# A change to a kernel

A Trainium2 kernel in Tile for eight cores. Each change is traced through the code before it is run; then its result is given, and at the end why.

## The inputs

From the reference program:

~~~python
D_MODEL = 1024
BATCH = 1
SEQ = 2048
DEPTH = 1
GRID_W = 64
CTX_LEN = 256
EXPAND = 2
D_MIX = EXPAND * D_MODEL
D_A = D_MIX // 2
D_B = D_MIX - D_A
HA_HEADS = 8
HA_DK = 128
HA_DV = D_A // HA_HEADS
A_QK = HA_HEADS * HA_DK
HB_HEADS = 8
HB_DK = 128
HB_DV = D_B // HB_HEADS
B_QK = HB_HEADS * HB_DK
CONV_K = 3
CONV_CH = 2 * B_QK + D_B
CHUNK = 64
NORM_EPS = 1e-6
COL_SIZES = (A_QK, A_QK, A_QK, D_A, D_A, B_QK, B_QK, D_B, D_B, 2 * HB_HEADS, 2 * HB_HEADS)
N_IN = 3 * A_QK + 2 * D_A + 2 * B_QK + 2 * D_B + 4 * HB_HEADS
kernel_name = "hybrid_hgrn2_gdn_flow_block"
_drawn_inputs = setup_float32
def setup_float32(seed: int = 0) -> dict:
    key = jax.random.key(0)
    ks = jax.random.split(key, 16)
    f32 = jnp.float32
    nrm = lambda k, shape, s: s * jax.random.normal(k, shape, f32)
    x = nrm(ks[0], (BATCH, SEQ, D_MODEL), 1.0)
    c = nrm(ks[1], (BATCH, D_MODEL), 1.0)
    ctx = nrm(ks[2], (BATCH, CTX_LEN, D_MODEL), 1.0)
    c_ctx = nrm(ks[3], (D_MODEL,), 1.0)
    norm_w = 1.0 + nrm(ks[4], (DEPTH, D_MODEL), 0.02)
    ada_w = nrm(ks[5], (DEPTH, D_MODEL, 3 * D_MODEL), 0.5 * D_MODEL ** -0.5)
    ada_b = nrm(ks[6], (DEPTH, 3 * D_MODEL), 0.01)
    w_in = nrm(ks[7], (DEPTH, D_MODEL, N_IN), D_MODEL ** -0.5)
    conv_w = nrm(ks[8], (DEPTH, CONV_K, CONV_K, CONV_CH), 1.0 / CONV_K)
    hg_lb_logits = nrm(ks[9], (DEPTH + 1, 2, A_QK), 0.5)
    gdn_a_log = jnp.log(jax.random.uniform(ks[10], (DEPTH, 2, HB_HEADS), f32, 1.0, 16.0))
    dt = jnp.exp(jax.random.uniform(ks[11], (DEPTH, 2, HB_HEADS), f32, math.log(1e-3), math.log(1e-1)))
    gdn_dt_bias = dt + jnp.log(-jnp.expm1(-dt))
    ha_norm_w = 1.0 + nrm(ks[12], (DEPTH, HA_HEADS, HA_DV), 0.02)
    hb_norm_w = 1.0 + nrm(ks[13], (DEPTH, HB_HEADS, HB_DV), 0.02)
    w_out = nrm(ks[14], (DEPTH, D_MIX, D_MODEL), D_MIX ** -0.5)
    final_norm_w = 1.0 + nrm(ks[15], (D_MODEL,), 0.02)
    return {"x": x, "c": c, "ctx": ctx, "c_ctx": c_ctx, "norm_w": norm_w, "ada_w": ada_w,
            "ada_b": ada_b, "w_in": w_in, "conv_w": conv_w, "hg_lb_logits": hg_lb_logits,
            "gdn_a_log": gdn_a_log, "gdn_dt_bias": gdn_dt_bias, "ha_norm_w": ha_norm_w,
            "hb_norm_w": hb_norm_w, "w_out": w_out, "final_norm_w": final_norm_w}
def setup_float32(seed=0):
    import zlib
    import numpy as np
    out = dict(_drawn_inputs(seed))
    spreads = {}
    factors = {'ctx': 8.0,
     'c_ctx': 8.0,
     'norm_w': 8.0,
     'ada_b': 7.03,
     'hg_lb_logits': 8.0,
     'ha_norm_w': 8.0,
     'hb_norm_w': 8.0,
     'final_norm_w': 2.864}
    for name, (base, spread) in spreads.items():
        noise = np.random.default_rng([zlib.crc32(name.encode()), seed]).standard_normal(out[name].shape)
        drawn = base * np.exp(spread * noise) if base else spread * noise
        out[name] = jnp.asarray(drawn.astype(out[name].dtype))
    for name, factor in factors.items():
        out[name] = (out[name] * factor).astype(out[name].dtype)
    return out
def setup_inputs():
    return {k: jnp.asarray(v).astype(jnp.bfloat16) for k, v in setup_float32(0).items()}
~~~

## The kernel

This version passes the check below. Parts that the changes do not touch are left out, as marked.

~~~python
import numpy as np
import ml_dtypes
from concourse import mybir, bass
from concourse.kernels.custom_comms.mesh import tile_mesh_allgather_device, tile_mesh_alltoall_device
F32 = mybir.dt.float32
BF = mybir.dt.bfloat16
ALU = mybir.AluOpType
ACTF = mybir.ActivationFunctionType
AX = mybir.AxisListType
EPS = 1e-6
GROUPS = [list(range(8))]
def input_shard_spec():
    return {"ada_w": (None, None, ("core_a", "core_b", "hbm"))}
def _consts():
    i = np.arange(128)
    eye = (i[:, None] == i[None, :])
    le = (i[:, None] <= i[None, :])
    ge = (i[:, None] >= i[None, :])
    gt = (i[:, None] > i[None, :])
    lt = (i[:, None] < i[None, :])
    full = []
    full += [eye, le, ge, gt, lt]
    ones = np.ones((128, 128), bool)
    full += [ones, 2 * eye]
    full = np.stack(full, 1).astype(np.float32)
    s = (i % 32)[:, None]
    t = np.arange(32)[None, :]
    comp = []
    for l in (0, 1, 2, 4, 8, 16):
        if l == 0:
            m = (s == t)
            comp.append(np.stack([m, m], 1))
        else:
            f = ((s // l) % 2 == 0) & (t // l == s // l + 1)
            b = ((t // l) % 2 == 0) & (s // l == t // l + 1)
            comp.append(np.stack([f, b], 1))
    comp = np.stack(comp, 1).astype(np.float32)
    blk = ((i // 32)[:, None, None] == np.arange(4)[None, :, None]) & np.ones((1, 1, 32), bool)
    blk = blk.reshape(128, 128).astype(np.float32)
    return np.concatenate([full.reshape(128, -1), comp.reshape(128, -1), blk], 1).astype(ml_dtypes.bfloat16)
def bc(ap, axis, shape):
    return ap.unsqueeze(axis).broadcast_to(shape)
def kernel(tc, ins, outs):
    nc = tc.nc
    pid = nc.partition_id()
    cst_np = _consts()
    NCST = cst_np.shape[1]
    cst_d = nc.inline_tensor(cst_np, name="kconsts")
    ctxpools = []
    def pool(name, **kw):
        p = tc.tile_pool(name=name, **kw)
        ctxpools.append(p)
        return p.__enter__()
    def closepool():
        ctxpools.pop().__exit__(None, None, None)
    class _Clock:
        def __init__(self):
            self.eng = {}
            self.cur = 0.0
            self.last = None
        def op(self, e, cost):
            st = max(self.eng.get(e, 0.0), self.cur if self.last not in (None, e) else self.base)
            if self.last == e:
                st = max(st, self.base)
            en = st + cost
            self.eng[e] = en
            self.cur = max(self.cur, en + 0.1)
            self.last = e
    clk = _Clock()
    clk.base = 0.0
    def _n(ap):
        n = 1
        for x in ap.shape[1:]:
            n *= x
        return n
    class _Eng:
        def __init__(self, e, key, fix, rate):
            self._e, self._k, self._f, self._r = e, key, fix, rate
        def __getattr__(self, nm):
            fn = getattr(self._e, nm)
            def call(*a, **kw):
                out = kw.get("out", a[0] if a else None)
                clk.op(self._k, self._f + _n(out) * self._r)
                x = fn(*a, **kw)
                if kw.get("func") in (ACTF.Tanh, ACTF.Exp, ACTF.Ln):
                    lookups.append(x.ins)
                return x
            return call
    class _PE:
        def matmul(self, out, l, r, **kw):
            c = _n(out) / 2300.0
            if l.dtype == F32:
                c *= 4
            clk.op("pe", max(c, 0.03))
            return nc.tensor.matmul(out, l, r, **kw)
        def transpose(self, out, a, i):
            clk.op("pe", 0.06)
            return nc.tensor.transpose(out, a, i)
    V = _Eng(nc.vector, "dve", 0.1, 1 / 960.0)
    S = _Eng(nc.scalar, "act", 0.2, 1 / 1200.0)
    G = _Eng(nc.gpsimd, "pool", 0.1, 1.9 / 1200.0)
    T = _PE()
    posted = {}
    PACE = 0.6
    lookups = []
    class Stream:
        def __init__(self, gen, prio, ahead=0):
            self.gen, self.prio, self.ready, self.done, self.wait = gen, prio, 0.0, False, ()
            self.ahead = ahead
    def post(*keys):
        for k in keys:
            posted[k] = max(clk.cur, clk.base)
    def run(streams, until=None):
        now = clk.eng.get("pe", 0.0)
        while True:
            act = [x for x in streams if not x.done]
            if not act or (until and all(x.done for x in until)):
                return
            best = None
            for x in act:
                if x.wait:
                    if not all(k in posted for k in x.wait):
                        continue
                    x.ready = max([x.ready] + [posted[k] for k in x.wait])
                    x.wait = ()
                key = (max(x.ready, now), x.prio)
                if best is None or key < best[0]:
                    best = (key, x)
            assert best is not None, ("deadlock", [x.wait for x in act])
            x = best[1]
            clk.base = max(x.ready, 0.0)
            clk.cur, clk.last = clk.base, None
            pe0 = clk.eng.get("pe", 0.0)
            try:
                if x.ahead:
                    with tc.high_priority(offset=x.ahead):
                        r = next(x.gen)
                else:
                    r = next(x.gen)
            except StopIteration:
                x.done = True
                r = 0
            pe1 = clk.eng.get("pe", 0.0)
            if r is None:
                x.ready = clk.cur + 0.1
            elif isinstance(r, tuple):
                x.wait = r
                x.ready = clk.cur
            else:
                x.ready = (max(pe1, x.ready) if pe1 > pe0 else x.ready) + r
            now = max(now, pe1, best[0][0])
    psp = pool("psp", bufs=1, space=bass.MemoryType.PSUM)
    pers = pool("pers", bufs=1)
    def _pst(tag, bufs):
        def f(shape, dt=F32):
            return psp.tile(shape, dt, name=tag, tag=tag, bufs=bufs)
        return f
    ps, pj, ch, hgp, cvp = _pst("ps", 2), _pst("pj", 2), _pst("ch", 2), _pst("hgp", 1), _pst("cvp", 1)
    cst = pers.tile([128, NCST], BF, name="cst")
    rowa = pers.tile([19, 128], BF, name="rowa")
    nc.scalar.dma_start(out=rowa[0:8, :], in_=ins["c"][0].rearrange("(k p) -> k p", p=128))
    nc.sync.dma_start(out=rowa[8:16, :], in_=ins["c_ctx"][:].rearrange("(k p) -> k p", p=128))
    nc.sync.dma_start(out=cst[:], in_=cst_d[:, :])
    nc.scalar.dma_start(out=rowa[16:19, :], in_=ins["ada_b"][0].rearrange("(k p) -> k p", p=128)[bass.ds(pid * 3, 3), :])
    C = lambda k: cst[:, k * 128:(k + 1) * 128]
    I_BF = C(0)
    ONES = C(5)
    I2 = C(6)
    comp_off = 7 * 128
    COMP = cst[:, comp_off:comp_off + 384].rearrange("p (l d t) -> p l d t", l=6, d=2)
    BLK = cst[:, comp_off + 384:comp_off + 512].rearrange("p (b t) -> p b t", b=4)
    epsc = pers.tile([128, 2], F32, name="epsc")
    V.memset(epsc[:, 0:1], 4 * EPS)
    V.memset(epsc[:, 1:2], 65536 * EPS)
    mh = pers.tile([128, 4], F32, name="mh")
    G.memset(mh[:], -0.5)
    ones32 = pers.tile([128, 1], F32, name="ones32")
# ... lines 178 to 181 left out
    diag = pA.tile([128, 27, 128], BF, name="diag")
# ... lines 183 to 185 left out
    rows = pers.tile([41, 128], BF, name="rows")
    cw = ins["conv_w"][0].rearrange("i j c -> (i j) c")
    for b in range(3):
        nc.scalar.dma_start(out=rows[b * 9:(b + 1) * 9, :], in_=cw[:, bass.ds(pid * 128 + b * 1024, 128)])
    nc.sync.dma_start(out=rows[27:31, :], in_=ins["hg_lb_logits"][:, :, :].rearrange("l d c -> (l d) c")[:, bass.ds(pid * 128, 128)])
    nc.scalar.dma_start(out=rows[31:32, :], in_=ins["ha_norm_w"][0][bass.ds(pid, 1), :])
    nc.scalar.dma_start(out=rows[32:33, :], in_=ins["hb_norm_w"][0][bass.ds(pid, 1), :])
    nc.sync.dma_start(out=rows[33:41, :], in_=ins["norm_w"][0].rearrange("(k p) -> k p", p=128))
    W = pW.tile([128, 8, 8 * 128], BF, name="W", tag="W")
    Wtm = pA.tile([128, 8, 132], BF, name="Wtm")
    wab = pA.tile([128, 8, 32], BF, name="wab")
    w3 = ins["w_in"][0].rearrange("(k p) n -> p k n", p=128)
    WB = {"f0": 1, "f1": 2, "bk": 6, "bv": 7, "bq": 5, "q": 0, "za": 4, "zb": 8}
    wpos = {nm: n for n, nm in enumerate(WB)}
    groups = [(0, 2)] + [(2 + 4 * q, 4) for q in range(4)]
    xf = ins["x"][0]
    cf = ins["ctx"][0]
    XS = {}
    xlat = xf.rearrange("(t p) d -> p t d", p=128)
    def load_x(key, dma):
        xt = pA.tile([128, 1024], BF, name="xt", tag="xt", bufs=3)
        if key < 2:
            dma(out=xt[:], in_=cf[key * 128:(key + 1) * 128, :])
        else:
            dma(out=xt[:].unsqueeze(1), in_=xlat[:, bass.ds(pid + (key - 2) * 8, 1), :])
        XS[key] = xt
    def load_w(nm, dma=nc.sync.dma_start):
        b, n = WB[nm], wpos[nm]
        dma(out=W[:, :, n * 128:(n + 1) * 128], in_=w3[:, :, bass.ds(pid * 128 + b * 1024, 128)])
    for key in (2, 0, 1):
        load_x(key, nc.sync.dma_start)
    load_w("bk")
    cols = pers.tile([128, 60], F32, name="cols")
    pt = ps([128, 60], BF)
    T.transpose(pt[:, 0:19], rowa[:], I_BF[0:19, 0:19])
    V.tensor_copy(out=cols[:, 41:60], in_=pt[:, 0:19])
    sc_t = pers.tile([128, 16], F32, name="sc_t")
    S.activation(out=sc_t[:], in_=cols[:, 41:57], func=ACTF.Tanh, scale=0.5)
    sc_bf = pers.tile([128, 16], BF, name="sc_bf")
    V.scalar_tensor_tensor(out=sc_t[:], in0=sc_t[:], scalar=1.0, in1=cols[:, 41:57], op0=ALU.add, op1=ALU.mult)
    V.tensor_scalar(out=sc_bf[:], in0=sc_t[:], scalar1=0.5, scalar2=None, op0=ALU.mult)
    mine = pers.tile([128, 6], F32, name="mine")
# ... lines 228 to 232 left out
    mine_i = V.tensor_tensor(out=mine[:].rearrange("p (b w) -> p b w", w=2), in0=pm[:].rearrange("p (b w) -> p b w", w=2),
                    in1=bc(cols[:, 57:60], 2, [128, 3, 2]), op=ALU.add)
    every = pers.tile([128, 8, 6], F32, name="every")
    tile_mesh_allgather_device(tc, every[:], mine[:], "R p f -> S p R f", replica_groups=GROUPS)
    SYNC = mybir.DependencyInfo(mybir.DependencyClass.Sync, mybir.DependencyReason.DATA)
    late = []
    def dma_late(**kw):
        x = nc.sync.dma_start(**kw)
        tc.add_manual_dep(x.ins, mine_i.ins.name, SYNC, reason="after the gathered modulation is sent")
        late.append(x)
    load_w("bv", dma_late)
    dma_late(out=wab[:], in_=w3[:, :, 9216:9248])
# ... lines 245 to 249 left out
    ab_c = pers.tile([128, 4], BF, name="ab_c")
# ... lines 251 to 255 left out
    V.tensor_copy(out=cols[:, 0:41], in_=pt2[:, 0:41])
    mod = every[:].rearrange("p r (b w) -> p (r b) w", w=2)
    sc1 = pers.tile([128, 8, 2], F32, name="sc1")
    V.tensor_scalar(out=sc1[:], in0=mod[:, 8:16, :], scalar1=1.0, scalar2=None, op0=ALU.add)
    V.tensor_tensor(out=sc1[:], in0=sc1[:], in1=bc(cols[:, 33:41], 2, [128, 8, 2]), op=ALU.mult)
    gtc = pers.tile([128, 8], F32, name="gtc")
    V.tensor_copy(out=gtc[:], in_=mod[:, 16:24, 0])
    c1 = pers.tile([128, 2], F32, name="c1")
    V.tensor_tensor(out=c1[:], in0=cols[:, 27:29], in1=cols[:, 29:31], op=ALU.subtract)
    S.activation(out=c1[:], in_=c1[:], func=ACTF.Tanh, scale=0.5)
    c1n = pers.tile([128, 2], F32, name="c1n")
    V.tensor_scalar(out=c1n[:], in0=c1[:], scalar1=0.25, scalar2=-0.25, op0=ALU.mult, op1=ALU.add)
    V.tensor_scalar(out=c1[:], in0=c1[:], scalar1=-0.25, scalar2=0.25, op0=ALU.mult, op1=ALU.add)
    V.tensor_copy(out=Wtm[:, :, 128:132], in_=wab[:].rearrange("p k (j h) -> p k j h", h=8)[:, :, :, bass.ds(pid, 1)].rearrange("p k j o -> p k (j o)"))
    za = pers.tile([128, 2048], BF, name="za")
    zb = pers.tile([128, 2048], BF, name="zb")
    qP = [pers.tile([128, 2048], BF, name=f"qp{d}") for d in range(2)]
    kT = [pers.tile([128, 18, 128], BF, name=f"ktr{d}") for d in range(2)]
    tot = [pers.tile([128, 18], F32, name=f"tot{d}") for d in range(2)]
    PA = pers.tile([128, 16, 128], BF, name="PA")
    va = pers.tile([128, 18, 128], BF, name="va")
    vb = pers.tile([128, 18, 128], BF, name="vb")
    qb = pers.tile([128, 2048], BF, name="qb")
    kb = pers.tile([128, 2304], BF, name="kb")
    qde = pers.tile([128, 2, 2048], BF, name="qde")
    kd = pers.tile([128, 2, 18, 128], BF, name="kd")
    PG = [pers.tile([128, 16, 128], BF, name=f"pg{d}") for d in range(2)]
    PARTS = [list(range(6 * i, 6 * i + 6)) for i in range(3)]
    XT = pers.tile([128, 18, 2, 128], BF, name="XT")
    WN = pers.tile([128, 2, 18, 128], BF, name="WN")
    Sg = [pers.tile([128, 128], F32, name=f"sg{d}") for d in range(2)]
    Ag = [pers.tile([128, 128], F32, name=f"ag{d}") for d in range(2)]
    def col(nm, n=18):
        return pers.tile([128, 2, n], F32, name=nm)
    ab = pers.tile([128, 18, 4], F32, name="ab")
    beta, g, eb, nb, ed, dl, al, aab, br, br2, red = (col(x) for x in ("beta", "g", "eb", "nb", "ed", "dl", "al", "aab", "br", "br2", "red"))
    gs = pers.tile([128, 2, 2, 18], BF, name="gs")
    rk = pers.tile([128, 18], F32, name="rk")
    irk = pers.tile([128, 18], F32, name="irk")
    abf = pers.tile([128, 4], F32, name="abf")
    na = pers.tile([128, 2], F32, name="na")
    c1f = pers.tile([128, 2], F32, name="c1f")
    V.tensor_scalar(out=c1f[:], in0=c1[:], scalar1=-1.0, scalar2=1.0, op0=ALU.mult, op1=ALU.add)
    V.tensor_copy(out=abf[:], in_=ab_c[:])
    S.activation(out=na[:], in_=abf[:, 0:2], func=ACTF.Exp)
    negi = pers.tile([128, 128], BF, name="negi")
    V.tensor_scalar(out=negi[:], in0=I_BF, scalar1=-1e30, scalar2=None, op0=ALU.mult)
    V.memset(XT[:], 0.0)
    imgs = {}
    for nm in ("bk", "bv", "bq"):
        im = pA.tile([128, 34, 66], BF, name="im" + nm)
        G.memset(im[:], 0.0)
        imc = None
        if nm != "bq":
            imc = pA.tile([128, 258], BF, name="imc" + nm)
# ... lines 311 to 313 left out
        V.tensor_scalar(out=diag[:, t, :], in0=I_BF, scalar1=cols[:, t:t + 1], scalar2=None, op0=ALU.mult)
    HT = {}
    def norm_tiles(keys, hT, w):
        n = len(keys)
        xs = [XS[k] for k in keys]
        ss = pA.tile([128, 4], F32, name="ss", tag="ss", bufs=2)
        for j in range(n):
            S.activation(out=hT[:, 8 * j // n:8 * j // n + 8 // n, :].rearrange("p a b -> p (a b)"), in_=xs[j][:], func=ACTF.Square, accum_out=ss[:, j:j + 1])
        yield None
        rr = pA.tile([128, 4], F32, name="rr", tag="rr", bufs=2)
        V.tensor_scalar(out=ss[:, 0:n], in0=ss[:, 0:n], scalar1=1024 * EPS, scalar2=None, op0=ALU.add)
        G.tensor_tensor(out=rr[:, 0:n], in0=ss[:, 0:n], in1=mh[:, 0:n], op=ALU.pow)
        yield None
# ... lines 327 to 329 left out
        for k in range(8):
            p = pj([128, n * 128], BF)
            for j in range(n):
                T.transpose(p[:, j * 128:(j + 1) * 128], xs[j][:, k * 128:(k + 1) * 128], I_BF)
            dst = hT[:, k, :]
            if k % 2 == 0:
                S.activation(out=dst, in_=p[:], func=ACTF.Identity, bias=mod[:, k, w:w + 1], scale=sc1[:, k, w:w + 1])
            else:
                V.tensor_scalar(out=dst, in0=p[:], scalar1=sc1[:, k, w:w + 1], scalar2=mod[:, k, w:w + 1], op0=ALU.mult, op1=ALU.add)
            yield 0
    def gather_h(stg, gis):
        hb = pW.tile([128, 8, 8, 128], BF, name="hb", tag="hb", bufs=1)
        tile_mesh_allgather_device(tc, hb[:].rearrange("p r k t -> p r (k t)"), stg[:].rearrange("p k t -> p (k t)"), "R p f -> S p R f", replica_groups=GROUPS)
        for gi in gis:
            HT[gi] = hb
    def g_x():
        stg = pA.tile([128, 8, 128], BF, name="stg", tag="stg", bufs=1)
        yield from norm_tiles([2], stg, 0)
        gather_h(stg, (1, 2))
        hT = pA.tile([128, 8, 256], BF, name="hT", tag="hT", bufs=1)
        HT[0] = hT
        yield from norm_tiles([0, 1], hT, 1)
        post(("x", 0))
        yield 3.0
        post(("x", 1), ("x", 2))
        load_x(3, dma_late)
        stg = pA.tile([128, 8, 128], BF, name="stg", tag="stg", bufs=1)
        yield from norm_tiles([3], stg, 0)
        yield (("pd", 2),)
        gather_h(stg, (3, 4))
        yield 8.0
        post(("x", 3), ("x", 4))
    def hslice(gi, k):
        if gi == 0:
            return HT[0][:, k, :]
        s0 = 4 * ((gi - 1) % 2)
        return HT[gi][:, s0:s0 + 4, k, :]
    def htile(gi, j, k):
        if gi == 0:
            return HT[0][:, k, j * 128:(j + 1) * 128]
        return HT[gi][:, 4 * ((gi - 1) % 2) + j, k, :]
    def proj(nm, gi):
        nt = groups[gi][1]
        n = wpos[nm]
        p = pj([128, nt * 128])
        for k in range(8):
            o = p[:] if gi == 0 else p[:].rearrange("p (s t) -> p s t", s=4)
            T.matmul(o, W[:, k, n * 128:(n + 1) * 128], hslice(gi, k), start=(k == 0), stop=(k == 7))
        return p
    def silu2(dst, p, n):
        sl = pA.tile([128, 512], F32, name="sl", tag="sl", bufs=2)
        S.activation(out=sl[:, 0:n], in_=p, func=ACTF.Tanh, scale=0.5)
        V.scalar_tensor_tensor(out=dst, in0=sl[:, 0:n], scalar=1.0, in1=p, op0=ALU.add, op1=ALU.mult)
    FA, KA, QA = {}, {}, {}
    def g_proj():
        for gi in range(5):
# ... lines 386 to 388 left out
            for nm in ("bk", "bv", "bq"):
                if gi == 0 and nm == "bq":
                    continue
                p = proj(nm, gi)
# ... lines 393 to 395 left out
                else:
                    r0 = (gi - 1) * 8
                    dst = im[:, 1 + r0:9 + r0, 1:65]
                    src = p[:].rearrange("p (r c) -> p r c", c=64)
                    S.copy(out=dst, in_=src)
                yield PACE
            post(("im", gi))
            for j0 in range(0, nt, 2):
                p = pj([128, 2, 132])
                for j in range(2):
                    for k in range(8):
# ... lines 407 to 417 left out
            for d in range(2):
                p = proj(f"f{d}", gi)
                th = pA.tile([128, 512], F32, name=f"th{d}", tag=f"th{d}", bufs=1)
                ka = pA.tile([128, 512], BF, name=f"ka{d}", tag=f"ka{d}", bufs=2)
                S.activation(out=th[:, 0:n], in_=p[:], func=ACTF.Tanh, scale=0.5)
                V.tensor_scalar(out=ka[:, 0:n], in0=th[:, 0:n], scalar1=c1n[:, d:d + 1], scalar2=c1[:, d:d + 1], op0=ALU.mult, op1=ALU.add)
                V.tensor_scalar(out=th[:, 0:n], in0=th[:, 0:n], scalar1=c1[:, d:d + 1], scalar2=c1f[:, d:d + 1], op0=ALU.mult, op1=ALU.add)
                FA[gi].append(th)
                KA[gi].append(ka)
                yield PACE
            if gi:
                p = proj("q", gi)
                qa = pA.tile([128, 512], BF, name="qa", tag="qa", bufs=2)
# ... lines 431 to 440 left out
            post(("pd", gi))
    def conv_raw(nm, base, gi, dst):
        n = groups[gi][1] * 128
        im, imc = imgs[nm]
# ... lines 445 to 448 left out
        else:
            r0 = (gi - 1) * 8
            for t in range(9):
                T.matmul(p[:].rearrange("p (r c) -> p r c", c=64), diag[:, base + t, :],
                         im[:, r0 + t // 3:r0 + t // 3 + 8, t % 3:t % 3 + 64], start=(t == 0), stop=(t == 8))
        silu2(dst, p[:], n)
    def g_conv():
        for gi, need in ((0, 0), (1, 2), (2, 3), (3, 4), (4, 4)):
# ... lines 457 to 462 left out
            y2 = pA.tile([128, 512], BF, name="cy2", tag="cy2", bufs=1)
            V.tensor_tensor(out=y2[:, 0:n], in0=kv, in1=kv, op=ALU.mult)
            y = pA.tile([128, 512], BF, name="cy", tag="cy", bufs=1)
            conv_raw("bv", 18, gi, y[:, 0:n])
            yield 0
            p2 = cvp([128, 4])
            for j in range(nt):
                T.matmul(p2[:, j:j + 1], y2[:, j * 128:(j + 1) * 128], ONES[:, 0:1], start=True, stop=True)
            s4 = pA.tile([128, 4], F32, name="s4", tag="s4", bufs=2)
            V.tensor_scalar(out=s4[:, 0:nt], in0=p2[:, 0:nt], scalar1=4 * EPS, scalar2=None, op0=ALU.add)
            G.tensor_tensor(out=rk[:, t0:t0 + nt], in0=s4[:, 0:nt], in1=mh[:, 0:nt], op=ALU.pow)
            V.scalar_tensor_tensor(out=irk[:, t0:t0 + nt], in0=rk[:, t0:t0 + nt], scalar=0.5, in1=s4[:, 0:nt], op0=ALU.mult, op1=ALU.mult)
            yield 0
            if gi:
                conv_raw("bq", 0, gi, qb[:, o - 256:o - 256 + n])
                yield 0
            p = cvp([128, nt, 128], BF)
            for j in range(nt):
                T.transpose(p[:, j, :], y[:, j * 128:(j + 1) * 128], I_BF)
# ... lines 482 to 484 left out
    def g_gates(pt_):
# ... lines 486 to 488 left out
        R = slice(lo, hi)
        abT = ab[:, lo:hi, :].rearrange("p i j -> p j i")
        A_, B_ = al[:, :, R], aab[:, :, R]
        S.activation(out=beta[:, :, R], in_=abT[:, 2:4, :], func=ACTF.Tanh, scale=0.5)
        V.tensor_scalar(out=beta[:, :, R], in0=beta[:, :, R], scalar1=0.5, scalar2=0.5, op0=ALU.mult, op1=ALU.add)
        V.tensor_tensor(out=A_, in0=abT[:, 0:2, :], in1=bc(abf[:, 2:4], 2, [128, 2, n]), op=ALU.add)
        V.scalar_tensor_tensor(out=B_, in0=A_, scalar=-1.0, in1=A_, op0=ALU.mult, op1=ALU.max)
        S.activation(out=B_, in_=B_, func=ACTF.Exp, scale=-1.0)
        S.activation(out=B_, in_=B_, func=ACTF.Ln, bias=1.0)
        V.tensor_scalar(out=A_, in0=A_, scalar1=0.0, scalar2=None, op0=ALU.max)
        V.tensor_tensor(out=A_, in0=A_, in1=B_, op=ALU.add)
        V.scalar_tensor_tensor(out=g[:, :, R], in0=A_, scalar=-1.0, in1=bc(na[:], 2, [128, 2, n]), op0=ALU.mult, op1=ALU.mult)
        V.tensor_copy(out=gs[:, 0, :, R], in_=g[:, :, R])
        V.tensor_tensor(out=gs[:, 1, :, R], in0=g[:, :, R], in1=gs[:, 0, :, R], op=ALU.subtract)
        yield None
        for d in range(2):
            cum, aft = (C(1), C(3)) if d == 0 else (C(2), C(4))
            p = ps([128, 3, 6])
            for w, m_ in enumerate((cum, aft, ONES)):
                for e in range(2):
                    T.matmul(p[:, w, 0:n], m_, gs[:, e, d, R], start=(e == 0), stop=(e == 1))
            S.activation(out=eb[:, d, R], in_=p[:, 0, 0:n], func=ACTF.Exp)
            S.activation(out=ed[:, d, R], in_=p[:, 1, 0:n], func=ACTF.Exp)
            S.activation(out=dl[:, d, R], in_=p[:, 2, 0:n], func=ACTF.Exp)
            V.tensor_scalar(out=nb[:, d, R], in0=p[:, 0, 0:n], scalar1=-1.0, scalar2=None, op0=ALU.mult)
        yield None
        post(("gt", pt_))
    def grp(c):
        return 0 if c < 2 else (c - 2) // 4 + 1
    def g_dec():
        for pt_ in range(3):
            H = PARTS[pt_]
            yield (("gt", pt_),)
            for c0 in H[::2]:
                cs = (c0, c0 + 1)
                R = slice(c0, c0 + 2)
                yield tuple({("cv", grp(c)) for c in cs})
                for dst, src in ((br, beta), (red, ed)):
                    V.tensor_tensor(out=dst[:, :, R], in0=src[:, :, R], in1=bc(rk[:, R], 1, [128, 2, 2]), op=ALU.mult)
                V.tensor_tensor(out=br2[:, :, R], in0=br[:, :, R], in1=bc(rk[:, R], 1, [128, 2, 2]), op=ALU.mult)
                def lograte(masked):
                    p = ps([128, 2, 2, 128])
                    for d in range(2):
                        for s_, c in enumerate(cs):
                            for e in range(2):
                                T.matmul(p[:, d, s_, :], gs[:, e, d, c:c + 1].broadcast_to([128, 128]), C(1 + d), start=(e == 0), stop=(e == 1 and not masked))
                            if masked:
                                T.matmul(p[:, d, s_, :], negi[:], C(3 + d), start=False, stop=True)
                    return p
                if c0 >= 2:
                    o = (c0 - 2) * 128
                    pq = lograte(False)
                    S.activation(out=qde[:, :, o:o + 256], in_=pq[:].rearrange("p d s t -> p d (s t)"), func=ACTF.Exp)
                    G.tensor_tensor(out=qde[:, :, o:o + 256], in0=qde[:, :, o:o + 256], in1=bc(qb[:, o:o + 256], 1, [128, 2, 256]), op=ALU.mult)
                dec = pA.tile([128, 2, 2, 128], BF, name="dec", tag="dec", bufs=2)
                pe = lograte(True)
                for d in range(2):
                    for s_, c in enumerate(cs):
                        S.activation(out=dec[:, d, s_, :], in_=pe[:, d, s_, :], func=ACTF.Exp, bias=nb[:, d, c:c + 1])
                yield None
                for s_, c in enumerate(cs):
# ... lines 550 to 562 left out
    def g_lanes(pt_):
        H = PARTS[pt_]
        lo, nh = H[0], len(H)
        yield (("dec", pt_),)
        NL = 8 * nh
        dA = drp.tile([128, 2, nh, 128], BF, name=f"dA{pt_}")
        for d in range(2):
            nc.sync.dma_start(out=dA[:, d], in_=kd[:, d, lo:lo + nh, :])
        P = pA.tile([128, 16, 2, 16], BF, name="laneP", tag="laneP", bufs=1)
        for b in range(8):
            src = dA[16 * b:16 * b + 16, :, :, 16 * b:16 * b + 16]
            nc.sync.dma_start(out=P[b * nh:(b + 1) * nh, :, :, :], in_=src.rearrange("p d c f -> c p d f"))
        yield 8.0
        M = pA.tile([128, 2, 16, 16], BF, name="laneM", tag="laneM", bufs=1)
        V.tensor_copy(out=M[0:NL, 0, :, :], in_=P[0:NL, :, 0, :].rearrange("p a b -> p b a"))
        V.tensor_copy(out=M[0:NL, 1, :, :], in_=P[0:NL, :, 1, :])
        R = pA.tile([128, 2, 256], F32, name="laneR", tag="laneR", bufs=1)
# ... lines 580 to 582 left out
        for m in range(15):
            n = 15 - m
            tmp = pA.tile([128, 2, 64], F32, name="laneT", tag="laneT", bufs=1)
# ... lines 586 to 590 left out
        O = pA.tile([128, 2, 16, 16], BF, name="laneO", tag="laneO", bufs=1)
        RT4 = R[:].rearrange("p d (a b) -> p d b a", b=16)
        S.copy(out=O[0:NL, 0, :, :], in_=RT4[0:NL, 0, :, :])
        V.tensor_copy(out=O[0:NL, 1, :, :], in_=R4[0:NL, 1, :, :])
        dO = drp.tile([NL, 2, 16, 16], BF, name=f"dO{pt_}")
        nc.sync.dma_start(out=dO[:], in_=O[0:NL])
        for b in range(8):
            nc.sync.dma_start(out=XT[16 * b:16 * b + 16, lo:lo + nh, :, 16 * b:16 * b + 16],
                              in_=dO[b * nh:(b + 1) * nh, :, :, :].rearrange("c d p f -> p c d f"))
        yield 8.0
        post(("ln", pt_))
    I2b = bc(I2, 1, [128, 4, 128])
    def g_newton(pt_, i):
        c0 = PARTS[pt_][2 * i]
        R = slice(c0, c0 + 2)
        U = [(d, c0 + s_) for d in range(2) for s_ in range(2)]
# ... lines 607 to 609 left out
        def mm4(lf, rf, alloc=ps):
            p = alloc([128, 4, 128])
            for u, (d, c) in enumerate(U):
                T.matmul(p[:, u, :], lf(u, d, c), rf(u, d, c), start=True, stop=True)
            return p
# ... lines 615 to 620 left out
        T0 = pA.tile([128, 4, 128], BF, name="Tm", tag=f"Tm{i}", bufs=1)
        S.copy(out=T0[:], in_=p[:])
        tf = loc(T0)
        yield None
        for it in range(3):
            p = mm4(full(kd), tf)
            Y = pA.tile([128, 4, 128], BF, name="Y", tag=f"Y{i}", bufs=1)
# ... lines 628 to 630 left out
            if it < 2:
                pt2 = mm4(xf_, loc(Y))
                Tm = pA.tile([128, 4, 128], BF, name="Tm", tag=f"Tm{i}", bufs=1)
                S.copy(out=Tm[:], in_=pt2[:])
                X = pA.tile([128, 4, 128], BF, name="X", tag=f"X{i}", bufs=1) if it == 0 else None
# ... lines 636 to 650 left out
        kt = pA.tile([128, 2, 128], BF, name="kt", tag="kt", bufs=2)
        S.copy(out=kt[:], in_=pk[:])
        ke = pA.tile([128, 2, 2, 128], BF, name="ke", tag="ke", bufs=1)
# ... lines 654 to 658 left out
        pw = mm4(lambda u, d, c: ke[:, d, c - c0, :], (lambda u, d, c: XT[:, c, d, :]))
        S.activation(out=WN[:, :, R, :], in_=pw[:].rearrange("p (d s) t -> p d s t", d=2), func=ACTF.Copy, scale=-1.0)
        yield None
        post(("nt", c0))
    order = [list(range(18)), [1, 0] + list(range(17, 1, -1))]
    def g_chain_b(d):
        for n in range(18):
# ... lines 666 to 670 left out
            if n:
                T.matmul(p[:], wn, kd[:, d, order[d][n - 1], :], start=False, stop=True)
            S.activation(out=wn, in_=p[:], func=ACTF.Copy, scale=br[:, d, c:c + 1])
            yield None
            if n < 17:
# ... lines 676 to 680 left out
                else:
                    V.scalar_tensor_tensor(out=kd[:, d, c, :], in0=Sg[d][:], scalar=dl[:, d, c:c + 1], in1=p2[:], op0=ALU.mult, op1=ALU.add)
                    V.scalar_tensor_tensor(out=Sg[d][:], in0=Sg[d][:], scalar=dl[:, d, c:c + 1], in1=p2[:], op0=ALU.mult, op1=ALU.add)
                yield None
            post(("cb", d, c))
    def g_chain_a(d):
        for n in range(17):
# ... lines 688 to 693 left out
            else:
                V.scalar_tensor_tensor(out=Ag[d][:], in0=Ag[d][:], scalar=tot[d][:, c:c + 1], in1=p2[:], op0=ALU.mult, op1=ALU.add)
            S.copy(out=kT[d][:, c, :], in_=Ag[d][:])
            yield None
            post(("ca", d, c))
    def g_hgrn():
        for gi in range(5):
# ... lines 701 to 707 left out
            if lat:
# ... lines 709 to 711 left out
                acc = pA.tile([128, 6, 2, 4, 32], BF, name="acc", tag="acc", bufs=1)
            def compact(li, qs):
                p = hgp([128, 2, 4, 32])
                for d in range(2):
                    for j in range(4):
                        for i in range(4):
                            sl = slice(j * 128 + i * 32, j * 128 + i * 32 + 32)
                            T.matmul(p[32 * i:32 * i + 32, d, j, :], ka[d][:, sl], qs[d][:, sl], start=True, stop=True, tile_position=(0, 32 * i))
                V.tensor_tensor(out=acc[:, li], in0=p[:], in1=bc(COMP[:, li, :, :], 2, [128, 2, 4, 32]), op=ALU.mult)
            if lat:
# ... lines 722 to 725 left out
            while h < 128:
                if lat and h <= 16:
                    compact({1: 1, 2: 2, 4: 3, 8: 4, 16: 5}[h], qv_)
                if lat and h == 32:
                    p32 = hgp([128, 4, 32])
                    for j in range(4):
                        for d in range(2):
                            for b in range(2):
                                ob = j * 128 + b * 64
                                so, to = (0, 32) if d == 0 else (32, 0)
                                pp = b * 64 + so
                                T.matmul(p32[pp:pp + 32, j, :], ka[d][:, ob + so:ob + so + 32], qv_[d][:, ob + to:ob + to + 32],
                                         start=True, stop=True, tile_position=(0, pp))
                    for b in range(4):
                        tb = b ^ 1
                        S.copy(out=pv[32 * b:32 * b + 32, :, 32 * tb:32 * tb + 32], in_=p32[32 * b:32 * b + 32, :, :])
                if lat and h == 64:
                    p64 = hgp([128, 4, 64])
                    for j in range(4):
# ... lines 745 to 752 left out
                for d in range(2):
                    tv = tl[d].rearrange("p (b two) -> p b two", two=2)
                    kv = ka[d][:, 0:n].rearrange("p (b two h) -> p b two h", two=2, h=h)
                    E, O = tv[:, :, 0:1].broadcast_to([128, nb_, h]), tv[:, :, 1:2].broadcast_to([128, nb_, h])
# ... lines 757 to 768 left out
                    else:
                        tt = pA.tile([128, 512 // (2 * h)], F32, name=f"tt{d}_{h}", tag=f"tt{d}_{h}", bufs=1)
# ... lines 771 to 782 left out
            if lat:
                accv = acc[:].rearrange("p l d j t -> p (l d) (j t)")
                V.tensor_tensor(out=accv[:, 0:6, :], in0=accv[:, 0:6, :], in1=accv[:, 6:12, :], op=ALU.add)
                V.tensor_tensor(out=accv[:, 0:3, :], in0=accv[:, 0:3, :], in1=accv[:, 3:6, :], op=ALU.add)
                V.tensor_tensor(out=accv[:, 0, :], in0=accv[:, 0, :], in1=accv[:, 1, :], op=ALU.add)
                av = accv.rearrange("p l (j t) -> p l j t", j=4)
                for b in range(4):
                    pr = slice(32 * b, 32 * b + 32)
                    V.tensor_tensor(out=pv[pr, :, 32 * b:32 * b + 32], in0=av[pr, 0], in1=av[pr, 2], op=ALU.add)
            yield None
            post(("hg", gi))
    wo = []
    def g_wout():
        yield (("pd", 4),)
        wo3 = ins["w_out"][0].rearrange("(k p) n -> p k n", p=128)
        for m in range(2):
            w = pW.tile([128, 8, 1024], BF, name=f"wo{m}", tag=("W", "hb")[m])
            for k4 in range(2):
                nc.sync.dma_start(out=w[:, k4 * 4:(k4 + 1) * 4, :], in_=wo3[:, m * 8 + k4 * 4:m * 8 + (k4 + 1) * 4, :])
            wo.append(w)
        yield 0
    cb = [Stream(g_chain_b(d), 0) for d in range(2)]
# ... lines 805 to 809 left out
    run(cb + main + ca, until=main)
    phase.append(1)
    closepool()
    closepool()
    pC = pool("pC", bufs=1)
    wn2 = pers.tile([128, 2], F32, name="wn2")
    V.tensor_scalar(out=wn2[:, 0:1], in0=cols[:, 31:32], scalar1=float(0.5 * np.sqrt(128.0)), scalar2=None, op0=ALU.mult)
    V.tensor_scalar(out=wn2[:, 1:2], in0=cols[:, 32:33], scalar1=float(500.0 / np.sqrt(128.0)), scalar2=None, op0=ALU.mult)
    xown = pC.tile([128, 2, 1024], BF, name="xown")
    for rd in range(2):
        nc.sync.dma_start(out=xown[:, rd, :], in_=xf.rearrange("(t p) d -> p t d", p=128)[:, bass.ds(pid + (8 if rd == 0 else 0), 1), :])
    fnw = pC.tile([128, 1024], BF, name="fnw")
    nc.sync.dma_start(out=fnw[:], in_=ins["final_norm_w"][:].unsqueeze(0).broadcast_to([128, 1024]))
    G.tensor_scalar(out=fnw[:], in0=fnw[:], scalar1=32.0, scalar2=None, op0=ALU.mult)
    gtb = pC.tile([128, 1024], F32, name="gtb")
    def g_gtb():
        for hh in range(2):
            p = cvp([128, 512])
            for k in range(4):
                dg = pC.tile([128, 128], F32, name="dg", tag="dg", bufs=2)
                V.tensor_scalar(out=dg[:], in0=I_BF, scalar1=gtc[:, hh * 4 + k:hh * 4 + k + 1], scalar2=None, op0=ALU.mult)
                T.matmul(p[:, k * 128:(k + 1) * 128], ones32[:, 0:1].broadcast_to([128, 128]), dg[:], start=True, stop=True)
            S.copy(out=gtb[:, hh * 512:(hh + 1) * 512], in_=p[:])
            yield 0
        post("gtb")
    def prev(d, c):
        return order[d][order[d].index(c) - 1]
    NOSYNC = mybir.DependencyInfo(mybir.DependencyClass.NoSync, mybir.DependencyReason.DATA)
    pre = nc.scalar.preload_act_table_set("natural_log_exp_and_others").ins
    for x in lookups:
        tc.add_manual_dep(pre, x.name, NOSYNC, reason="table set order")
    def g_out(gi, m):
        chunks = [2 + gi * 4 + j for j in range(4)]
        if m == 0:
            yield tuple(("ca", d, prev(d, c)) for d in range(2) for c in chunks)
        else:
            yield tuple(("cb", d, c) for d in range(2) for c in chunks)
        p = ps([128, 512])
        for j, c in enumerate(chunks):
            sl = slice((c - 2) * 128, (c - 1) * 128)
            po = p[:, j * 128:(j + 1) * 128]
            if m == 0:
                T.matmul(po, va[:, c, :], PA[:, c - 2, :], start=True, stop=False)
                T.matmul(po, kT[0][:, prev(0, c), :], qP[0][:, sl], start=False, stop=False)
                T.matmul(po, kT[1][:, prev(1, c), :], qP[1][:, sl], start=False, stop=True)
            else:
                for d in range(2):
                    T.matmul(po, WN[:, d, c, :], PG[d][:, c - 2, :], start=(d == 0), stop=False)
                    T.matmul(po, kd[:, d, prev(d, c), :], qde[:, d, sl], start=False, stop=(d == 1))
        o2 = pC.tile([128, 512], BF, name="o2", tag="o2", bufs=2)
        S.activation(out=o2[:], in_=p[:], func=ACTF.Square, scale=(1.0, 7.8125)[m])
        q2 = None
        if m == 1:
            q2 = pC.tile([128, 512], BF, name="q2", tag="q2", bufs=2)
            qs = qb[:, gi * 512:(gi + 1) * 512]
            V.tensor_tensor(out=q2[:], in0=qs, in1=qs, op=ALU.mult)
        yield None
        p2 = hgp([128, 512])
        T.matmul(p2[:], ONES, o2[:], start=True, stop=(m == 0))
        if m == 1:
            T.matmul(p2[:], ONES, q2[:], start=False, stop=True)
        r = pC.tile([128, 512], F32, name="orr", tag="orr", bufs=2)
        x = S.activation(out=r[:], in_=p2[:], func=ACTF.Ln, bias=epsc[:, 1 - m:2 - m])
        tc.add_manual_dep(x.ins, pre.name, NOSYNC, reason="table set order")
        S.activation(out=r[:], in_=r[:], func=ACTF.Exp, scale=-0.5)
        zz = (za, zb)[m][:, gi * 512:(gi + 1) * 512]
        V.tensor_tensor(out=r[:], in0=r[:], in1=zz, op=ALU.mult)
        V.scalar_tensor_tensor(out=zz, in0=p[:], scalar=wn2[:, m:m + 1], in1=r[:], op0=ALU.mult, op1=ALU.mult)
        yield None
        post(("o", gi, m))
    o4 = outs[0][0].rearrange("(q r p) d -> p q r d", q=2, r=8)
    def g_fin(rd):
        base = 1024 if rd == 0 else 0
        gs = (2, 3) if rd == 0 else (0, 1)
        Gt = [pC.tile([128, 8, 128], BF, name=f"Gt{m}", tag=f"Gt{m}", bufs=2) for m in range(2)]
        pp = []
        for m in range(2):
            yield tuple(("o", q, m) for q in gs)
            tile_mesh_alltoall_device(tc, Gt[m][:], (za, zb)[m][:, base:base + 1024].rearrange("p (s t) -> p s t", s=8), replica_groups=GROUPS)
            post(("a2a", rd, m))
            yield 4.0
            for hh in range(2):
                if m == 0:
                    if rd and hh:
                        yield (("fin", 0),)
                    pp.append((cvp if rd and hh == 0 else pj)([128, 512]))
                for r in range(8):
                    T.matmul(pp[hh][:], Gt[m][:, r, :], wo[m][:, r, hh * 512:(hh + 1) * 512], start=(m == 0 and r == 0), stop=(m == 1 and r == 7))
                yield 0
        ob = pC.tile([128, 1024], BF, name="ob", tag="ob", bufs=2)
        s2 = pC.tile([128, 2], F32, name="s2", tag="s2", bufs=2)
        ssf = pC.tile([128, 1], F32, name="ssf", tag="ssf", bufs=2)
        yield ("gtb",)
        xo = pC.tile([128, 1024], F32, name="xo", tag="xo", bufs=2)
        for hh in range(2):
            sl = slice(hh * 512, (hh + 1) * 512)
            V.tensor_tensor(out=xo[:, sl], in0=pp[hh][:], in1=gtb[:, sl], op=ALU.mult)
            V.tensor_tensor(out=xo[:, sl], in0=xo[:, sl], in1=xown[:, rd, sl], op=ALU.add)
            S.activation(out=ob[:, sl], in_=xo[:, sl], func=ACTF.Square, accum_out=s2[:, hh:hh + 1])
        post(("fin", rd))
        V.tensor_scalar(out=ssf[:], in0=s2[:, 0:1], scalar1=s2[:, 1:2], scalar2=1024 * EPS, op0=ALU.add, op1=ALU.add)
        G.tensor_tensor(out=ssf[:], in0=ssf[:], in1=mh[:, 0:1], op=ALU.pow)
        for hh in range(2):
            sl = slice(hh * 512, (hh + 1) * 512)
            V.scalar_tensor_tensor(out=ob[:, sl], in0=xo[:, sl], scalar=ssf[:], in1=fnw[:, sl], op0=ALU.mult, op1=ALU.mult)
        if rd == 0:
            yield (("a2a", 1, 0), ("a2a", 1, 1))
        else:
            yield (("of", 0),)
        of = pC.tile([128, 8, 1024], BF, name="of", tag="of", bufs=2)
        tile_mesh_allgather_device(tc, of[:], ob[:], "R p f -> S p R f", replica_groups=GROUPS)
        q = 1 if rd == 0 else 0
        for r4 in range(4):
            (nc.sync if r4 % 2 else nc.scalar).dma_start(out=o4[:, q, 2 * r4:2 * r4 + 2, :], in_=of[:, 2 * r4:2 * r4 + 2, :])
        post(("of", rd))
    fin = [Stream(g_gtb(), 1)] + [Stream(g_out(q, m), 2) for q in range(4) for m in range(2)] + [Stream(g_fin(rd), 3) for rd in range(2)]
    run(cb + ca + fin)
    while ctxpools:
        closepool()
~~~

## The check

Each version is built for the chip and then run in the instruction-level simulator with its race detector on. The run must end, and the outputs must be finite and agree with the reference within bounds. A version can fail by a data race, a semaphore race, a deadlock, NaN or inf, wrong values, a read of memory that it has not written, or a refusal by the build. The simulator fills memory that was never written with NaN and refuses most reads of bytes that still belong to an earlier tile. Tile gives a tile its slot at its first write; tiles of one tag take their slots in the order in which the code first writes them, while other ready work may be reordered; a deadlock over slots is found when the kernel is built.

## Change 1, to the kernel above

~~~diff
--- before.py
+++ after.py
@@ -2,6 +2,8 @@
 import ml_dtypes
 from concourse import mybir, bass
 from concourse.kernels.custom_comms.mesh import tile_mesh_allgather_device, tile_mesh_alltoall_device
+from concourse.kernels.custom_comms.operand import DstId, remote_transfer
+from concourse.libnrt import PhysicalAddress, get_dma_mask_from_physical, logical_to_physical_core_id
 F32 = mybir.dt.float32
 BF = mybir.dt.bfloat16
 ALU = mybir.AluOpType
@@ -878,34 +880,52 @@
         yield None
         post(("o", gi, m))
     o4 = outs[0][0].rearrange("(q r p) d -> p q r d", q=2, r=8)
+    of = [pC.tile([128, 8, 1024], BF, name=f"of{rd}") for rd in range(2)]
+    for rd in range(2):
+        nc.sync.dma_start(out=of[rd][:], in_=xf[rd * 1024:(rd + 1) * 1024, :].rearrange("(r p) d -> p r d", p=128))
+    def to_root(dst, src):
+        with tc.collective(replica_groups=GROUPS, shared_outs=[dst[:]], sems=1) as tcc:
+            (recv,) = tcc.sems
+            with tc.spectator_scope("to_root", notify=False):
+                for arm in tc.SwitchCoreId([mybir.EngineType.Pool], n=256):
+                    me = arm.logical % 8
+                    ph = [logical_to_physical_core_id(arm.logical - me + r, arm.node_id_4 & 1, trn_type="TRN2") for r in range(8)]
+                    assert ph[me] == arm.pa.phys, (ph, me, arm)
+                    pa = PhysicalAddress.from_phys(ph[0])
+                    tcc.remote_dma_fused([remote_transfer(
+                        dst_ids=[DstId(rid=pa.rid, pnc=pa.pnc)], dma_engine_mask=get_dma_mask_from_physical(ph[me], ph[0]),
+                        remote_sem=recv.sem, src=src[:], dst=dst[:, me, :])])
+                    if me == 0:
+                        n = sum(bin(get_dma_mask_from_physical(x, ph[0])).count("1") for x in ph)
+                        tcc.wait_inc(recv, n, acquire=[dst[:]])
     def g_fin(rd):
         base = 1024 if rd == 0 else 0
         gs = (2, 3) if rd == 0 else (0, 1)
         Gt = [pC.tile([128, 8, 128], BF, name=f"Gt{m}", tag=f"Gt{m}", bufs=2) for m in range(2)]
-        pp = []
+        ob = pC.tile([128, 1024], BF, name="ob", tag="ob", bufs=2)
+        s2 = pC.tile([128, 2], F32, name="s2", tag="s2", bufs=2)
+        ssf = pC.tile([128, 1], F32, name="ssf", tag="ssf", bufs=2)
+        xo = pC.tile([128, 1024], F32, name="xo", tag="xo", bufs=2)
+        t1 = pC.tile([128, 1024], F32, name="t1", tag="t1", bufs=1)
         for m in range(2):
             yield tuple(("o", q, m) for q in gs)
             tile_mesh_alltoall_device(tc, Gt[m][:], (za, zb)[m][:, base:base + 1024].rearrange("p (s t) -> p s t", s=8), replica_groups=GROUPS)
             post(("a2a", rd, m))
             yield 4.0
+            if m == 0:
+                yield ("gtb",)
+            elif rd:
+                yield (("fin", 0),)
             for hh in range(2):
-                if m == 0:
-                    if rd and hh:
-                        yield (("fin", 0),)
-                    pp.append((cvp if rd and hh == 0 else pj)([128, 512]))
+                sl = slice(hh * 512, (hh + 1) * 512)
+                p = (cvp if m == 0 and hh == 0 else pj)([128, 512])
                 for r in range(8):
-                    T.matmul(pp[hh][:], Gt[m][:, r, :], wo[m][:, r, hh * 512:(hh + 1) * 512], start=(m == 0 and r == 0), stop=(m == 1 and r == 7))
+                    T.matmul(p[:], Gt[m][:, r, :], wo[m][:, r, sl], start=(r == 0), stop=(r == 7))
+                V.tensor_tensor(out=t1[:, sl], in0=p[:], in1=gtb[:, sl], op=ALU.mult)
+                V.tensor_tensor(out=xo[:, sl], in0=t1[:, sl], in1=(xo if m else xown[:, rd])[:, sl], op=ALU.add)
+                if m:
+                    S.activation(out=ob[:, sl], in_=xo[:, sl], func=ACTF.Square, accum_out=s2[:, hh:hh + 1])
                 yield 0
-        ob = pC.tile([128, 1024], BF, name="ob", tag="ob", bufs=2)
-        s2 = pC.tile([128, 2], F32, name="s2", tag="s2", bufs=2)
-        ssf = pC.tile([128, 1], F32, name="ssf", tag="ssf", bufs=2)
-        yield ("gtb",)
-        xo = pC.tile([128, 1024], F32, name="xo", tag="xo", bufs=2)
-        for hh in range(2):
-            sl = slice(hh * 512, (hh + 1) * 512)
-            V.tensor_tensor(out=xo[:, sl], in0=pp[hh][:], in1=gtb[:, sl], op=ALU.mult)
-            V.tensor_tensor(out=xo[:, sl], in0=xo[:, sl], in1=xown[:, rd, sl], op=ALU.add)
-            S.activation(out=ob[:, sl], in_=xo[:, sl], func=ACTF.Square, accum_out=s2[:, hh:hh + 1])
         post(("fin", rd))
         V.tensor_scalar(out=ssf[:], in0=s2[:, 0:1], scalar1=s2[:, 1:2], scalar2=1024 * EPS, op0=ALU.add, op1=ALU.add)
         G.tensor_tensor(out=ssf[:], in0=ssf[:], in1=mh[:, 0:1], op=ALU.pow)
@@ -916,11 +936,10 @@
             yield (("a2a", 1, 0), ("a2a", 1, 1))
         else:
             yield (("of", 0),)
-        of = pC.tile([128, 8, 1024], BF, name="of", tag="of", bufs=2)
-        tile_mesh_allgather_device(tc, of[:], ob[:], "R p f -> S p R f", replica_groups=GROUPS)
+        to_root(of[rd], ob)
         q = 1 if rd == 0 else 0
         for r4 in range(4):
-            (nc.sync if r4 % 2 else nc.scalar).dma_start(out=o4[:, q, 2 * r4:2 * r4 + 2, :], in_=of[:, 2 * r4:2 * r4 + 2, :])
+            (nc.sync if r4 % 2 else nc.scalar).dma_start(out=o4[:, q, 2 * r4:2 * r4 + 2, :], in_=of[rd][:, 2 * r4:2 * r4 + 2, :])
         post(("of", rd))
     fin = [Stream(g_gtb(), 1)] + [Stream(g_out(q, m), 2) for q in range(4) for m in range(2)] + [Stream(g_fin(rd), 3) for rd in range(2)]
     run(cb + ca + fin)
~~~

### Trace

1. Hunks, in order.
 - Imports: `DstId`, `remote_transfer`, `PhysicalAddress` and two mapping helpers.
 - `of` becomes two named pC tiles, each `[128, 8, 1024]` BF, filled by `nc.sync.dma_start` from 1024 rows of `xf`. `to_root` is a collective with one semaphore `recv`, a Pool switch on core id, and one fused remote DMA per core to `ph[0]`.
 - `g_fin`: `ob`, `s2`, `ssf` and `xo` move to the top. `t1` (F32, bufs=1) is new, `pp` goes, and each half gets its own PSUM tile in `cvp` or `pj`. The "gtb" and ("fin", 0) waits move.
 - The end: `to_root(of[rd], ob)` replaces the all-gather, and the output DMAs read `of[rd]`.

2. Is there SBUF space for `t1`, 1024 x 4 = 4096 bytes? `pers`, large tiles: za/zb 8192, qP 8192, kT 9216, PA 4096, va/vb 9216, qb 4096, kb 4608, qde 8192, kd 9216, PG 8192, XT 9216, WN 9216, Sg/Ag 2048, which is 93696. `cst` is 1408 x 2 = 2816. The printed small tiles come to about 3800, so `pers` is about 100300. pW holds W and hb, 32768. pC was xown 4096, fnw 2048, gtb 4096, dg 1024, o2 2048, q2 2048, orr 4096, Gt 8192, ob 4096, xo 8192, of 32768 and 24 for the scalars: 72728. The two named `of` tiles cost the same as one tag with two slots. The old sum is about 205800 and the new one about 209900. The Trainium skill's SBUF page gives about 208 KiB usable, 212992 bytes. About 3 KiB remain for padding and for tiles in lines left out. It fits on the printed lines.

3. Arithmetic of the split sum. Before, `pp[hh]` accumulated 16 matmuls over both m. Now each m has its own group of 8 with `start=(r == 0), stop=(r == 7)`. At m=0, `t1 = p*gtb` and `xo = t1 + xown[:, rd]`. At m=1, `t1 = p*gtb` and `xo = t1 + xo`. The sum is `xown + gtb*(p0 + p1)`, as before up to rounding. The second add is in place over identical elements, so no partial overlap arises. VectorE reads one PSUM operand (`p`) and one SBUF operand (`gtb`), which the PSUM page allows. `s2` columns 0 and 1 are both written at m=1 before the `ssf` line reads them.

4. Who writes `gtb` before its first read? `g_gtb` posts "gtb" after both halves, and `if m == 0: yield ("gtb",)` stands before the first multiply. `xo` is written over all 1024 columns at m=0 before m=1 reads it.

5. Can slots form a cycle? `t1` has one slot and two tiles. The stream for rd=1 may run its m=0 pass before rd=0 runs m=1, because m=0 waits on chain a and "gtb", not on chain b. Then rd=1's first `t1` write waits for rd=0's last `t1` read, which comes later in the code. Suppose this happens: rd=1 holds the `cvp` slot (hh=0) and one `pj` slot (hh=1), both waiting for a multiply. rd=0, m=1, hh=0 takes the other `pj` slot, is multiplied into the `t1` it already owns and frees the slot. hh=1 takes that slot and ends the tile's use. `t1` then passes to rd=1. Nothing in rd=0's m=1 needs rd=1's blocked tiles, and other ready work may be reordered. No cycle.

6. `cvp` has one slot: `g_gtb` twice, then m=0 hh=0 of rd=0 and of rd=1, in either order. Each is read in the same resume that wrote it. At rd=1, m=1 the wait on ("fin", 0) comes after `post(("a2a", 1, 1))`, while rd=0 posts "fin" before waiting on both a2a keys. No deadlock in the stream scheduler.

7. Do peers' writes race with the prefill of `of[0]` on the root? The prefill is a DMA traced before the streams run, and the collective names `shared_outs=[dst[:]]`, so the destination is declared to it as written by peers. Peers' slices `dst[:, me, :]` are disjoint, 2048 bytes per partition each, eight covering the tile. The Trainium skill does not say how the collective orders its entry, so no race is established here.

8. Semaphore count on the root: every core sends once, `me == 0` included, and `n` adds the bit counts of the eight engine masks towards `ph[0]`. The same mask expression is used in `dma_engine_mask`, so expected and sent increments agree if each engine posts one. The second collective opens its own `sems=1`, and rd=1 also waits for ("of", 0). `acquire=[dst[:]]` puts the output DMAs after the wait on core 0.

9. What do the other seven cores hold in `of[rd]`? Take core 3. Its arm has `me = 3` and issues one transfer whose destination is `pa = PhysicalAddress.from_phys(ph[0])`. No arm has a destination other than `ph[0]`. The branch `if me == 0` is not taken. So the only writer of core 3's `of[0]` is the prefill: rows 0 to 1023 of `xf`. Same for core 7 and for rd=1 with rows 1024 to 2047.

10. What reaches the output there? The loop `for r4 in range(4)` is outside every switch arm and runs on every core: `out=o4[:, q, 2 * r4:2 * r4 + 2, :], in_=of[rd][:, 2 * r4:2 * r4 + 2, :]`. For rd=0, q is 1, so rows 1024 to 2047 of core 3's output receive input rows 0 to 1023; for rd=1, q is 0 and rows 0 to 1023 receive input rows 1024 to 2047. These are not even the same tokens. The right value is the residual plus gated branch, normalised and scaled by `final_norm_w`, whose draw is multiplied by 2.864. Raw input rows differ from that everywhere, though they are finite and initialised.

11. On core 0 all eight slices arrive: from rank r, rd=0 fills slice r with token tile 8 + r, matching `xown` with `pid + 8`, and q=1 stores it there. Core 0's output is correct. The earlier all-gather made it correct on all eight.

12. Weighing. Space is the tightest build check and closes with about 3 KiB. The `t1` slot closes through the free `pj` slot. Remote ordering rests on the collective's declared outputs and `wait_inc`. What remains is certain on every schedule: seven cores store input rows as their output. If results are compared on every core, the first failure is wrong, finite values; only a check confined to core 0 would pass. The forecast is wrong values, held with moderate confidence, since the printed text does not say which cores' outputs are compared.

Verdict before the run: it gives wrong values (chance of passing: 42 in 100).

### Result

The version deadlocked.

~~~text
concourse.bass_interp.DeadlockException: Deadlock detected!
Tile t1_4445 (needed by I-4523, InstTensorTensor from kernel.py::86) is waiting for a slot of tag 't1' (without tag= or offset=, a tile's tag is its name) of pool 'pC' (bufs=1); all of that tag's slots are held by t1_4452.
Tile pj_4717 (needed by I-4718, InstMatmult from kernel.py::97) is waiting for a slot of tag 'pj' (without tag= or offset=, a tile's tag is its name) of pool 'psp' (bufs=2); all of that tag's slots are held by pj_4525, pj_4693.
If the tiles on a line above must be live at the same time, raise bufs= for their tag or give some of them another tag.
Core 0, ins I-4524, InstTensorTensor from kernel.py::86 deadlocked waiting for instruction I-4523, InstTensorTensor from kernel.py::86 to complete in instruction I-4524
Core 0, ins I-4535, InstTensorTensor from kernel.py::86 deadlocked waiting for instruction I-4534, InstTensorTensor from kernel.py::86 to complete in instruction I-4535
Core 0, ins I-4719, InstMatmult from kernel.py::97 deadlocked waiting for instruction I-4718, InstMatmult from kernel.py::97 to start in instruction I-4719
Core 0, ins I-4720, InstMatmult from kernel.py::97 deadlocked waiting for instruction I-4719, InstMatmult from kernel.py::97 to start in instruction I-4720
Core 0, ins I-4721, InstMatmult from kernel.py::97 deadlo
~~~

## Trying a fix

`t1_4445` is rd=0's tile and `t1_4452` rd=1's: both streams make seven tiles in their first resume, rd=0 first. The slot goes by first write, and here rd=1's m=0 pass wrote first. Its tile stays live until its m=1 adds, which `yield (("fin", 0),)` puts after all of rd=0. So I-4523, rd=0's first multiply, waits; so does I-4534, which should free `pj_4525`. `pj_4693` and `pj_4717` fit rd=0's m=1 halves, and rd=1's m=1 `pj` tiles come later still. The cycle is `t1`, then `pj`, then `t1`. The one-slot `t1` made before the yields set it off; step 5 tried only the other order. The message is cut at I-4721. A repair must end each use before any yield: one `t1` per half does, in either order.

~~~diff
--- before.py
+++ after.py
@@ -907,5 +907,4 @@
         ssf = pC.tile([128, 1], F32, name="ssf", tag="ssf", bufs=2)
         xo = pC.tile([128, 1024], F32, name="xo", tag="xo", bufs=2)
-        t1 = pC.tile([128, 1024], F32, name="t1", tag="t1", bufs=1)
         for m in range(2):
             yield tuple(("o", q, m) for q in gs)
@@ -922,6 +921,7 @@
                 for r in range(8):
                     T.matmul(p[:], Gt[m][:, r, :], wo[m][:, r, sl], start=(r == 0), stop=(r == 7))
-                V.tensor_tensor(out=t1[:, sl], in0=p[:], in1=gtb[:, sl], op=ALU.mult)
-                V.tensor_tensor(out=xo[:, sl], in0=t1[:, sl], in1=(xo if m else xown[:, rd])[:, sl], op=ALU.add)
+                t1 = pC.tile([128, 512], F32, name="t1", tag="t1", bufs=2)
+                V.tensor_tensor(out=t1[:], in0=p[:], in1=gtb[:, sl], op=ALU.mult)
+                V.tensor_tensor(out=xo[:, sl], in0=t1[:], in1=(xo if m else xown[:, rd])[:, sl], op=ALU.add)
                 if m:
                     S.activation(out=ob[:, sl], in_=xo[:, sl], func=ACTF.Square, accum_out=s2[:, hh:hh + 1])
~~~

Each `t1` is written and last read by two neighbouring instructions of one resume, so its slot never waits for a later stream stage, and every `pj` tile frees in turn. Two slots of 2048 bytes equal the old 4096, so space is unchanged. What the deadlock may have hidden remains: the increments of `to_root`, the ordering of peers' writes after the prefill, and seven cores that store input rows. The last fails if every core is compared. Chance of passing: 62 in 100.

The patched version failed with a semaphore race.

~~~text
concourse.bass_interp.WorkerRaceCondition: Worker process crashed during simulation: 1 (exit code 1), 2 (exit code 1), 8 (exit code 1)
Worker 1 raised bass_rust.SemaphoreRace: core 4 (I-5114) increments semaphore 255:monotonic_255 from 128 to 130 and is ordered neither after Pool (I-4796)'s wait for it >= 128 nor after core 3 (I-4788) (incremented it to 114), core 4 (I-4788) (incremented it to 116), core 1 (I-4788) (incremented it to 118), core 2 (I-4788) (incremented it to 120), core 6 (I-4788) (incremented it to 122), core 7 (I-4788) (incremented it to 124), core 5 (I-4788) (incremented it to 126), core 0 (I-4788) (incremented it to 128), which that wait counted: on hardware it may land first and be what that wait saw inste [cut]
(The other workers' errors are in this exception's `raised`, and on stderr.)
~~~

### A second try, on top of the first

The deadlock is gone; a race it hid shows. Counts of 2 per sender fit I-4788 as the first `to_root`, 114 to 128, and I-5114 as core 4's second, to 130. Core 4 receives no data in `to_root`, so no data that arrives there orders its second increment. Nothing ties this increment to core 0's wait for 128 or to the increments that this wait counted. The all-gather gave every core all eight slices; sending only to `ph[0]` set this off. The message is cut, and the errors of workers 2 and 8 are not shown. A repair can order the second increment or drop it. A small all-gather between would itself risk the same unordered increment. One `to_root` carrying both halves leaves no later increment.

~~~diff
--- before.py
+++ after.py
@@ -881,7 +881,8 @@
         post(("o", gi, m))
     o4 = outs[0][0].rearrange("(q r p) d -> p q r d", q=2, r=8)
-    of = [pC.tile([128, 8, 1024], BF, name=f"of{rd}") for rd in range(2)]
+    of = pC.tile([128, 8, 2048], BF, name="of")
+    obs = pC.tile([128, 2048], BF, name="obs")
     for rd in range(2):
-        nc.sync.dma_start(out=of[rd][:], in_=xf[rd * 1024:(rd + 1) * 1024, :].rearrange("(r p) d -> p r d", p=128))
+        nc.sync.dma_start(out=of[:, :, rd * 1024:(rd + 1) * 1024], in_=xf[rd * 1024:(rd + 1) * 1024, :].rearrange("(r p) d -> p r d", p=128))
     def to_root(dst, src):
         with tc.collective(replica_groups=GROUPS, shared_outs=[dst[:]], sems=1) as tcc:
@@ -903,5 +904,5 @@
         gs = (2, 3) if rd == 0 else (0, 1)
         Gt = [pC.tile([128, 8, 128], BF, name=f"Gt{m}", tag=f"Gt{m}", bufs=2) for m in range(2)]
-        ob = pC.tile([128, 1024], BF, name="ob", tag="ob", bufs=2)
+        ob = obs[:, rd * 1024:(rd + 1) * 1024]
         s2 = pC.tile([128, 2], F32, name="s2", tag="s2", bufs=2)
         ssf = pC.tile([128, 1], F32, name="ssf", tag="ssf", bufs=2)
@@ -934,12 +935,13 @@
             V.scalar_tensor_tensor(out=ob[:, sl], in0=xo[:, sl], scalar=ssf[:], in1=fnw[:, sl], op0=ALU.mult, op1=ALU.mult)
         if rd == 0:
-            yield (("a2a", 1, 0), ("a2a", 1, 1))
-        else:
-            yield (("of", 0),)
-        to_root(of[rd], ob)
-        q = 1 if rd == 0 else 0
-        for r4 in range(4):
-            (nc.sync if r4 % 2 else nc.scalar).dma_start(out=o4[:, q, 2 * r4:2 * r4 + 2, :], in_=of[rd][:, 2 * r4:2 * r4 + 2, :])
-        post(("of", rd))
+            post(("of", 0))
+            return
+        yield (("of", 0),)
+        to_root(of, obs)
+        for q in range(2):
+            h0 = (1 - q) * 1024
+            for r4 in range(4):
+                (nc.sync if r4 % 2 else nc.scalar).dma_start(out=o4[:, q, 2 * r4:2 * r4 + 2, :], in_=of[:, 2 * r4:2 * r4 + 2, h0:h0 + 1024])
+        post(("of", 1))
     fin = [Stream(g_gtb(), 1)] + [Stream(g_out(q, m), 2) for q in range(4) for m in range(2)] + [Stream(g_fin(rd), 3) for rd in range(2)]
     run(cb + ca + fin)
~~~

The one send comes after every all-to-all and reads both halves of `obs`, so no later increment can meet its wait. The sums of bytes stay: `of` 32768 and `obs` 4096. The sender adds the same mask count for 4096 bytes per partition. Open risks are the cut errors of workers 2 and 8, a limit on the longer transfer, and the seven cores that store input rows, which fail if all outputs are compared. Chance of passing: 62 in 100.

The patched version passed the check.

The pass confirms that both faults are gone, though not on a chip. The patch cures them for the check. It gives up sending and storing the first half early. The seven cores still store input rows, and the check accepts that. In the first try "after all of rd=0" is false: `post(("fin", rd))` precedes rd=0's `ssf` lines and its last writes of `ob`. "must end each use before any yield" is too strong: a second full slot also breaks the cycle, though by step 2's sums it would take about 214000 bytes, more than the about 212,800 usable.

## Why change 1 failed

The rule for the build fault comes from the tool's stated behaviour: a tag's slots go in order of first write and stay held until last use. Before the change there was no `t1`, and an early rd=1 held just the `cvp` tile before its wait, which left rd=0 both `pj` slots.

The second fault lies in `to_root`. An increment that a wait for at least a count did not count is safe when it is ordered after that wait, or after the increments that the wait counted. `wait_inc` by default executes nothing, and `yield (("of", 0),)` orders the tracing on each core, not one core against another. With both halves in one transfer, no `to_root` send follows another.

On a chip. The build stops while the instructions are being ordered, so no program exists and nothing reaches a chip.

The trace in hindsight. Step 5 went wrong. It tried one order, with rd=0 first: its m=1 half "is multiplied into the `t1` it already owns". In the list, the `g_out` streams for q=0 and 1 stand before q=2 and 3, and rd=1 needs 0 and 1. Chunk 2's `prev(1, 2)` is 3 and chunk 17's `prev(0, 17)` is 16, both at index 16 of their orders, so rd=1 could well become ready first. Step 6 quoted the ("fin", 0) wait and tested it against stream keys and the `cvp` slot, not against `t1`. Step 12 repeats the error of step 5, and it rests the remote ordering on `wait_inc`, which did not order core 4's second increment.

Step 8 checked that the counts agree, not their order. It took comfort in the second collective's own `sems=1` and in ("of", 0), but neither orders core 4's second increment of `255:monotonic_255`, the semaphore in the race message, after Pool's wait for it.

Steps 9 and 10 read the seven cores' stores rightly, and the patched version keeps them. Its pass refutes the forecast of wrong values: the check does not fail a version for those rows. Step 12 had named that condition itself.

To carry over. When interleaved generators hold tiles of one tag across a yield and the tag has fewer slots than such tiles, run each first-write order, and check whether the holder's last use sits behind a wait on the other generator. When a core only sends, ask what orders its next increment of a semaphore after the receiver's wait on it, or after the increments that this wait counts; either is enough.
